# A change to a kernel

A Trainium2 kernel in raw Bass. Each change is traced through the code before it is run; then its result is given, and at the end why.

## The inputs

From the reference program:

~~~python
D_MODEL = 1024
BATCH = 1
SEQ = 512
DEPTH = 1
DEC_BATCH = 8
DEC_SEQ = 4
PAST_LEN = 256
PAGE_SIZE = 128
HEAD_DIM = 64
NSA_HEADS = D_MODEL // 128
NSA_KV_HEADS = 2
DSA_HEADS = D_MODEL // 128
DSA_KV_HEADS = 2
N_NSA_KV = 6
CMP_BLOCK = 32
CMP_STRIDE = 16
CMP_HIDDEN = 2 * HEAD_DIM
SEL_BLOCK = 64
N_SEL = 16
WINDOW = 512
IDX_HEADS = 4
IDX_DIM = 64
DSA_TOPK_MAX = 256
ROPE_THETA = 10000.0
Q_BLOCK = 128
EPS = 1e-6
NEG = -1e30
FORCED_SCORE = 1e4
IN_WIDTHS = (
    NSA_HEADS * HEAD_DIM,
    N_NSA_KV * NSA_KV_HEADS * HEAD_DIM,
    NSA_HEADS * 3,
    NSA_HEADS * HEAD_DIM,
    DSA_HEADS * HEAD_DIM,
    2 * DSA_KV_HEADS * HEAD_DIM,
    IDX_HEADS * IDX_DIM,
    IDX_DIM,
    IDX_HEADS,
    DSA_HEADS * HEAD_DIM,
    2 * D_MODEL,
)
IN_TOTAL = sum(IN_WIDTHS)
kernel_name = 'nsa_dsa_gated_hybrid_step'
_drawn_inputs = setup_inputs
def setup_inputs(seed: int = 0) -> dict:
    key = jax.random.key(seed)
    ks = jax.random.split(key, 20)
    f32 = jnp.float32
    n_pages = PAST_LEN // PAGE_SIZE
    n_used = DEC_BATCH * n_pages
    n_pool = n_used + (n_used + 3) // 4
    wb = min(WINDOW, PAST_LEN)
    width = NSA_HEADS * HEAD_DIM
    def nrm(k, shape, s=1.0):
        return jax.random.normal(k, shape, f32) * s
    page_table = jax.random.permutation(ks[0], n_pool)[:n_used].reshape(DEC_BATCH, n_pages).astype(jnp.int32)
    return {
        'x_prompt': nrm(ks[1], (BATCH, SEQ, D_MODEL)),
        'x_sample': nrm(ks[2], (DEC_BATCH, DEC_SEQ, D_MODEL)),
        'cache_nsa_kv': nrm(ks[3], (DEPTH, n_pool, PAGE_SIZE, 4, NSA_KV_HEADS, HEAD_DIM)),
        'cache_dsa_kv': nrm(ks[4], (DEPTH, n_pool, PAGE_SIZE, 2, DSA_KV_HEADS, HEAD_DIM)),
        'cache_dsa_idx_k': nrm(ks[5], (DEPTH, n_pool, PAGE_SIZE, IDX_DIM)),
        'state_nsa_win_kv': nrm(ks[6], (DEPTH, DEC_BATCH, wb, 2, NSA_KV_HEADS, HEAD_DIM)),
        'page_table': page_table,
        'c_prompt': nrm(ks[7], (BATCH, D_MODEL)),
        'c_sample': nrm(ks[8], (DEC_BATCH, D_MODEL)),
        'norm_g': 1.0 + nrm(ks[9], (DEPTH, D_MODEL), 0.02),
        'w_ada': nrm(ks[10], (DEPTH, D_MODEL, 3 * D_MODEL), 0.5 * D_MODEL ** -0.5),
        'b_ada': nrm(ks[11], (DEPTH, 3 * D_MODEL), 0.01),
        'w_in': nrm(ks[12], (DEPTH, D_MODEL, IN_TOTAL), D_MODEL ** -0.5),
        'cmp_pe': nrm(ks[13], (DEPTH, 2, CMP_BLOCK, HEAD_DIM), 0.1),
        'cmp_w1': nrm(ks[14], (DEPTH, 2, CMP_BLOCK * HEAD_DIM, CMP_HIDDEN), (CMP_BLOCK * HEAD_DIM) ** -0.5),
        'cmp_w2': nrm(ks[15], (DEPTH, 2, CMP_HIDDEN, HEAD_DIM), CMP_HIDDEN ** -0.5),
        'w_up_nsa': nrm(ks[16], (DEPTH, width, D_MODEL), width ** -0.5),
        'w_up_dsa': nrm(ks[17], (DEPTH, DSA_HEADS * HEAD_DIM, D_MODEL), (DSA_HEADS * HEAD_DIM) ** -0.5),
        'w_out': nrm(ks[18], (DEPTH, D_MODEL, D_MODEL), D_MODEL ** -0.5),
        'final_g': 1.0 + nrm(ks[19], (D_MODEL,), 0.02),
    }
def setup_inputs(seed=0):
    import zlib
    import numpy as np
    out = dict(_drawn_inputs(seed))
    spreads = {}
    factors = {'cache_nsa_kv': 4.409,
     'cache_dsa_kv': 2.688,
     'cache_dsa_idx_k': 3.016,
     'norm_g': 2.921,
     'b_ada': 4.218,
     'cmp_pe': 8.0,
     'cmp_w1': 3.86,
     'cmp_w2': 3.099,
     'final_g': 2.84}
    for name, (base, spread) in spreads.items():
        noise = np.random.default_rng([zlib.crc32(name.encode()), seed]).standard_normal(out[name].shape)
        drawn = base * np.exp(spread * noise) if base else spread * noise
        out[name] = jnp.asarray(drawn.astype(out[name].dtype))
    for name, factor in factors.items():
        out[name] = (out[name] * factor).astype(out[name].dtype)
    return out
~~~

## The kernel

This version passes the check below. Parts that the changes do not touch are left out, as marked.

~~~python
# ... lines 1 to 3 stand in the diff
F32 = mybir.dt.float32
F32R = mybir.dt.float32r
I32 = mybir.dt.int32
ALU = mybir.AluOpType
ACT = mybir.ActivationFunctionType
AX = mybir.AxisListType
P = 128
D = 1024
KT = D // P
SEQ = 512
NSEQ, NEW = 8, 4
NS = NSEQ * NEW
TOK = SEQ + NS
PAST = 256
PAGE = 128
NPAGE = PAST // PAGE
NT = 5
HD = 64
TOPK_P, TOPK_S = 128, (PAST + NEW) // 4
NCP, NCS = 31, 15
R_PROMPT, R_PE, R_SAMPLE = (0, 21 * 16), (4 * 16, 25 * 16), 5 * 16
R_BASE = (0, R_SAMPLE)
# ... lines 26 to 35 left out
NQ, NKV, DQ, DKV, IQ, NZ, DZ, MG = 0, 512, 1816, 2328, 2584, 1304, 2908, 3420
T_JOBS = [(IQ, 324), (NKV, 512), (NQ, 512), (DQ, 512), (NKV + 512, 280), (DKV, 256)]
# ... lines 38 to 43 stand in the diff
G_JOBS = [("z", 0), ("z", 1)] + [(k, c) for c in range(2) for k in ("mn", "un", "md", "ud")] + [("y", 0), ("y", 1)]
JOBS = [("T", i) for i in range(6)] + G_JOBS
G_EVAC = {"z": "a", "mn": "a", "md": "a", "un": "v", "ud": "v", "y": "v"}
PIECES = [2 if k in ("un", "ud") else 4 for k, _ in JOBS]
FIRST = [sum(PIECES[:i]) for i in range(len(JOBS) + 1)]
# ... lines 49 to 115 left out
LAST_OF = {owner(u): i for i, u in enumerate(UNITS) if REAL[i]}
# ... lines 117 to 122 left out
def _plan_loads():
# ... lines 124 to 127 left out
    for job, extra in ((1, [("ada", 4, 0)]), (2, []),
                       (3, [("cmpw", 0, 0), ("ada", 4, 1)]),
                       (4, [("cmpw", 1, 0), ("ada", 5, 0)]), (5, [("ada", 5, 1)])):
# ... lines 131 to 133 left out
    LOADS.append(("w", 6, 1))
# ... lines 135 to 140 stand in the diff
CACHED_BEFORE = [("w", 1, 0), ("w", 3, 0), ("cmpw", 1, 0)]
# ... lines 142 to 156 left out
    at = 0
# ... lines 158 to 165 left out
def tables():
# ... lines 167 to 177 left out
    put("mcmp", mc.reshape(P, 128))
# ... lines 179 to 185 stand in the diff
    s4, g, j, tt = p // 32, p % 32 // 16, p % 16 // 4, p % 4
# ... lines 187 to 209 left out
def spread(ap, at, n):
    dims = [list(d) for d in ap.ap]
    return bass.AP(ap.tensor, ap.offset, dims[:at] + [[0, n]] + dims[at:])
def build(nc, a, o):
    ctx = ExitStack()
    with ctx:
        def sb(name, shape, dt=F32, st=ctx):
            return st.enter_context(nc.sbuf_tensor(name, shape, dt))
        def sem(name):
            return ctx.enter_context(nc.semaphore(name))
        tab = sb("tab", [P, NTAB])
        def tb(name, rows=P):
            return tab[0:rows, TAB[name][0]:TAB[name][1]]
        ident = tb("ident")
        hT = [sb(f"hT_{n}", [P, KT, TOK], F32R) for n in ("hi", "lo")]
        stage = [sb(f"stage{i}", [P, 2048]) for i in range(SLOTS)]
# ... lines 226 to 232 stand in the diff
        gT = sb("norm_gT", [P, KT])
        norm = sb("norm_stats", [P, 32])
        stats = sb("softmax_stats", [P, 4, 8])
        pages = sb("page_row", [1, NSEQ * NPAGE], I32)
# ... lines 237 to 243 stand in the diff
        knew = [None] + [sb(f"k_new_{n}", [P, NS], F32, abc) for n in ("slc", "win", "dsa")]
        kni = sb("k_new_idx", [HD, NS], F32, abc)
# ... lines 246 to 249 left out
        V = [None] + [sb(f"v_{n}", [P, NT, P], F32, abc) for n in ("slc", "win", "dsa")]
# ... lines 251 to 254 left out
        ab = ExitStack()
        stg = sb("staging", [P, 3, NT * 512], F32, ab)
        rope_b = sb("rope_b", [P, 2, 512], F32, ab)
# ... lines 258 to 261 left out
        relu_s = sb("relu_dots_sample", [P, NKS], F32, ab)
# ... lines 263 to 268 stand in the diff
        probT = sb("probT", [P, 2, 2, SEQ], F32, c_only)
# ... lines 270 to 280 left out
        sg2 = sb("sig_d", [P, 4, TOK], F32, d)
        mt = sb("merged", [P, 4, TOK], F32, d)
        yb = sb("y", [P, NT, D], F32, d)
        fgb = sb("final_g", [P, D], F32, d)
        gateP = sb("gate_prompt", [P, D], F32, d)
# ... lines 286 to 292 left out
        pe32 = aT[0:32, P:2 * P]
# ... lines 294 to 300 stand in the diff
        bank = [psum[:, i, :] for i in range(8)]
        in_tab, in_tab2, in_c, in_small, in_w2, in_cached = sem("in_tab"), sem("in_tab2"), sem("in_c"), sem("in_small"), sem("in_w2"), sem("in_cached")
        in_x = [sem(f"in_x{t}") for t in range(NT)]
# ... lines 304 to 311 left out
        small_made = sem("small_made")
        mod_done, mod_copied = sem("mod_done"), sem("mod_copied")
# ... lines 314 to 324 stand in the diff
        pt_done, pt_act, pt_dve = sem("pt_done"), sem("pt_act"), sem("pt_dve")
        pv_done, o_copied = sem("pv_done"), sem("o_copied")
        oS_laid, oS_turned = sem("oS_laid"), sem("oS_turned")
        g_done, g_act, g_dve = sem("g_done"), sem("g_act"), sem("g_dve")
        z_mul, oz_hi, oz_lo = sem("z_mul"), sem("oz_hi"), sem("oz_lo")
        m_made, mT_hi, mT_lo = sem("m_made"), sem("mT_hi"), sem("mT_lo")
        in_fg, in_xy = sem("in_fg"), sem("in_xy")
        gate_spread, gate_done, gate_made = sem("gate_spread"), sem("gate_done"), sem("gate_made")
        y_sum, y_sq, y_ms, y_root, y_out = sem("y_sum"), sem("y_sq"), sem("y_ms"), sem("y_root"), sem("y_out")
        def arrived(eng, key):
            i = LOAD_AT[key]
# ... lines 336 to 345 stand in the diff
            eng.wait_ge(aux_act if e == "a" else aux_dve, sum(x[3] == e for x in AUX[:i + 1]))
# ... lines 347 to 350 left out
        G0 = 6
        POOL_SPLITS = FIRST[G0]
        GA, GV = [0], [0]
        for kind, _ in G_JOBS:
# ... lines 355 to 357 left out
        def g_read(eng, g, t):
            if G_EVAC[G_JOBS[g][0]] == "a":
                eng.wait_ge(g_act, GA[g] + t + 1)
# ... lines 361 to 367 stand in the diff
                each = blocks_of(job)
                if t % each == each - 1:
# ... lines 370 to 379 stand in the diff
            return x.rearrange("p (h n) -> p h n", h=2)
# ... lines 381 to 385 left out
        def piece(n):
            job = max(j for j in range(len(JOBS)) if FIRST[j] <= n)
            q = n - FIRST[job]
            w = T_JOBS[JOBS[job][1]][1] if JOBS[job][0] == "T" else 512
            return ("w", job, q // 2), q % 2, w
# ... lines 391 to 401 left out
        def blocks_of(job):
            return 2 if JOBS[job][0] in ("un", "ud") else 1
# ... lines 404 to 410 stand in the diff
            return x.rearrange("p (j g d) -> p g j d", g=2, j=4)
# ... lines 412 to 458 left out
        def _(sp):
# ... lines 460 to 485 left out
            for i, key in enumerate(LOADS):
# ... lines 487 to 490 left out
                if former is not None:
# ... lines 492 to 497 stand in the diff
                st = ring[s]
# ... lines 499 to 547 left out
        def _(pool):
# ... lines 549 to 551 left out
            pool.memset(kzi[:, :, :], 0.0)
# ... lines 553 to 562 stand in the diff
                if n >= 2:
# ... lines 564 to 569 left out
            for job in range(6):
                if job == 1:
                    pool.dma_start(o["win_s"][0, :, 0:PAST - NEW].rearrange("s w x g d -> s (w x g d)"),
                                   a["state_nsa_win_kv"][0, :, NEW:PAST].rearrange("s w x g d -> s (w x g d)"))\
                        .then_inc(stored["old"], 16)
                for n in before_evac(job):
# ... lines 576 to 605 stand in the diff
                    continue
                kind, b, _, t = (*unit, 0)[:4]
# ... lines 608 to 610 left out
                if kind == "P":
                    n = NCP if b == CMP else P * (t + 1)
                    for g in range(2):
                        pool.tensor_scalar(prob[:, u % 4, g, 0:n], prob[:, u % 4, g, 0:n], s[:, 6 + g:7 + g], 1.0,
                                           ALU.mult, ALU.mult).then_inc(scaled, 1)
                else:
# ... lines 617 to 624 stand in the diff
            for name in ("idx", "kv", "dkv", "win"):
                pool.wait_ge(stored[name], 32)
            pool.wait_ge(stored["old"], 16)
        @block.tensor
        def _(pe):
            mm = pe.matmul
            def three(out, left, right, first, last, **kw):
                mm(out, left[0], right[0], start=first, stop=False, skip_group_check=True)
                mm(out, left[1], right[0], start=False, stop=False, skip_group_check=True)
                return mm(out, left[0], right[1], start=False, stop=last, skip_group_check=True)
# ... lines 635 to 679 left out
            for w in range(2):
                for k in range(KT):
                    last = mm(bank[7][:, 16 * (w * KT + k):16 * (w * KT + k) + 9],
                              mod[:, D * w + P * k:D * w + P * k + P], tb("gsel"), start=True, stop=True)
# ... lines 684 to 689 stand in the diff
                    q = n - FIRST[job]
                    _, _, w = piece(n)
                    if job == 0:
                        pe.wait_ge(h_lo, H_ORDER.index(2 * q + 1) + 1)
# ... lines 694 to 723 stand in the diff
                        residual_gate(q)
            def residual_gate(q):
                if q == 0:
# ... lines 727 to 729 left out
                    for k in range(KT):
                        mm(bank[5 + k // 4][:, P * (k % 4):P * (k % 4) + P], gate_p[:, k, :], ident, start=True, stop=True)
# ... lines 732 to 738 stand in the diff
                g = job - G0
# ... lines 740 to 766 left out
            def stg_tile(buf, t):
                return stg[0:rows(t), buf, 512 * t:512 * t + 512]
# ... lines 769 to 772 left out
            def aux(slot):
                for i, (at, kind, n, _) in enumerate(AUX):
# ... lines 775 to 789 left out
                    elif kind == "qi":
                        pe.wait_ge(roped, NT * (J_IDX + 1))
                        last = turn_tiles(out, lambda t: stg_tile(0, t)[:, P * n:P * n + P])
# ... lines 793 to 804 stand in the diff
                        pe.wait_ge(roped, NT * (job + 1))
# ... lines 806 to 809 left out
                    elif kind == "ikT":
                        pe.wait_ge(in_cached, 16 * 16)
                        for m in range(4):
# ... lines 813 to 819 stand in the diff
                            mm(out[:, 0:PAST], iqz[:, P * s:P * s + P], ikTs[:, s, :],
# ... lines 821 to 831 left out
                    elif kind in ("q", "qs"):
# ... lines 833 to 839 stand in the diff
                            return stg_tile(buf, t)[:, P * j:P * j + P]
# ... lines 841 to 848 stand in the diff
                        src = cached[:, :].rearrange("p (s r c) -> p s r c", s=NSEQ, r=2)
# ... lines 850 to 881 left out
                    elif kind == "cvs":
                        for x in range(8):
                            at = 16 * (8 * n + x)
                            last = mm(out[0:NCS, HD * x:HD * x + HD], aT[:, at:at + NCS], w2[:, 1, :],
                                      start=True, stop=True)
                    elif kind == "selx":
                        pe.wait_ge(sel_made, 1)
# ... lines 889 to 895 stand in the diff
            pe.wait_ge(in_tab2, 16)
            for job in range(G0):
                token_major(job, hT)
            def keys(b, t):
                return NCP if b == CMP else P * (t + 1)
            def bank_free(h):
                if h < 4:
                    pe.wait_ge(t_dve, NT * (G0 - 1) + h + 1)
                    return
                u = max(i for i in range(len(UNITS)) if AT[i] <= h - 4)
                if UNITS[u][0] in "KT":
                    pe.wait_ge(exped if h - 4 > AT[u] else masked, SIG[u] + 1)
                else:
                    pe.wait_ge(exped, SIG[u] + h - 4 - AT[u] + 1)
            def scores(u):
# ... lines 911 to 914 left out
                if kind in "PS" and b == DSA:
# ... lines 916 to 922 stand in the diff
                    bank_free(AT[u] + 1)
                    pe.transpose(out[1][:, 0:NS], stg_tile(STG[J_DKV], 4)[:, 0:P], ident[0:NS, 0:NS]).then_inc(s_done, 1)
                elif kind == "P":
                    j, t = unit[2:]
                    left = qT[PLAIN if b == CMP else ROT if b < DSA else DSAQ][:, j, P * t:P * t + P]
# ... lines 928 to 943 left out
                else:
                    T = unit[2]
# ... lines 946 to 1043 left out
        def _(act):
# ... lines 1045 to 1047 left out
            def tell(s):
                told[id(s)] = told.get(id(s), 0) + 1
                latest[:] = [s, told[id(s)]]
                return s, 1
# ... lines 1052 to 1054 left out
            def link(ins):
                ins.then_inc(*tell(act_step))
                own()
# ... lines 1058 to 1088 left out
            for i, k in enumerate(H_ORDER):
# ... lines 1090 to 1095 stand in the diff
                if job == J_KV:
                    act.wait_ge(x_turned, KT + 1)
                if job == J_NQ:
                    act.wait_ge(ab_done, 1)
                if job == J_DKV:
# ... lines 1101 to 1113 stand in the diff
                        A(st[:, 384:512], ps[:, 384:512], ACT.Copy)
# ... lines 1115 to 1213 left out
            for job in range(G0, len(JOBS)):
# ... lines 1215 to 1246 left out
                if kind == "y":
                    for n in before_evac(job):
# ... lines 1249 to 1264 stand in the diff
        @block.vector
        def _(dve):
            told = {}
            latest = []
            def tell(s):
                told[id(s)] = told.get(id(s), 0) + 1
                latest[:] = [s, told[id(s)]]
                return s, 1
# ... lines 1273 to 1275 left out
            def link(ins):
                ins.then_inc(*tell(dve_step))
                own()
# ... lines 1279 to 1332 left out
            def read_tiles(job):
# ... lines 1334 to 1339 left out
                if job == J_DQ:
                    dve.wait_ge(stored["kv"], 32)
# ... lines 1342 to 1350 stand in the diff
                    own()
# ... lines 1352 to 1354 left out
                    ra = stg[0:r, STG[job], 512 * t + c0:512 * t + c0 + HD * H]
# ... lines 1356 to 1362 stand in the diff
                        x, ra, rb = (y.rearrange("p (h d) -> p h d", h=H) for y in (x, ra, rb))
                        cos, sin = (spread(y, 1, H) for y in (cos, sin))
# ... lines 1365 to 1367 left out
            def aux(slot):
                for i, (at, kind, n, e) in enumerate(AUX):
# ... lines 1370 to 1373 left out
                    if kind == "dots":
                        d = DOTS.index(n)
# ... lines 1376 to 1382 stand in the diff
                        stt(out=score[:, t - 1, 0:m], in0=relu_d[:, d % 2, 0:m], scalar=iw[:, t, h:h + 1], in1=acc,
                            op0=ALU.mult, op1=ALU.add).then_inc(*tell(score_added))
# ... lines 1385 to 1394 stand in the diff
                        continue
# ... lines 1396 to 1414 left out
                    elif kind == "grow":
                        link(tt(gtmp[:, :], src[:, 0:24], tb("headmask"), ALU.mult))
# ... lines 1417 to 1432 stand in the diff
                link(dve.max(top8[0:n, :], row))
# ... lines 1434 to 1451 left out
            for job in range(G0):
# ... lines 1453 to 1457 left out
                    rounds(2, 4)
# ... lines 1459 to 1465 stand in the diff
            def mask_max(u):
# ... lines 1467 to 1491 left out
                else:
                    T = UNITS[u][2]
# ... lines 1494 to 1584 left out
            for job in range(G0, len(JOBS)):
# ... lines 1586 to 1591 left out
                for t in range(4 if kind != "y" else 0):
# ... lines 1593 to 1603 left out
                    elif kind in ("un", "ud"):
# ... lines 1605 to 1611 left out
                        tt(part(dst, t), product(job, t), part(gate, t), ALU.mult).then_inc(*tell(g_dve))
                        if kind == "ud":
# ... lines 1614 to 1619 stand in the diff
                if kind == "y":
                    for n in before_evac(job):
                        split_lo(n)
                        if job == len(JOBS) - 2 and n == FIRST[job] + 2:
# ... lines 1624 to 1661 stand in the diff
                    for n in after_evac(job):
# ... lines 1663 to 1680 left out
    for name, shape in OUTPUTS:
# ... lines 1682 to 1685 left out
~~~

## The check

Each version is built for the chip and then run in the instruction-level simulator with its race detector on. The run must end, and the outputs must be finite and agree with the reference within bounds. A version can fail by a data race, a semaphore race, a deadlock, NaN or inf, wrong values, a read of memory that it has not written, or a refusal by the build. The simulator fills memory that was never written with NaN and refuses most reads of bytes that still belong to an earlier tile.

## Change 1, to the kernel above

~~~diff
--- before.py
+++ after.py
@@ -1,3 +1,4 @@
+import math
 from contextlib import ExitStack
 import concourse.bass as bass
 from concourse import mybir
@@ -38,6 +39,7 @@
 J_IDX, J_KV, J_NQ, J_DQ, J_WIN, J_DKV = range(6)
 ROPED = [(0, 5), (256, 2), (0, 8), (0, 8), (0, 2), (0, 2)]
 STG = [0, 1, 0, 1, 2, 0]
+BY_QUARTERS = (J_IDX, J_NQ, J_DQ)
 ACT_READS = [1, 1, 1, 0, 1, 1]
 CMP, SLC, WIN, DSA = range(4)
 PLAIN, ROT, DSAQ = range(3)
@@ -135,6 +137,8 @@
     for job in range(7, len(JOBS)):
         weights(job)
 _plan_loads()
+TILES = (4, 0, 1, 2, 3)
+SAMPLED = [i for i, x in enumerate(JOBS) if x[0] in "Ty"]
 SLOTS = 2
 FIRST_SLOTS, N_FIRST = 4, 8
 H_ORDER = [0, 1, KT, *range(2, KT)]
@@ -179,7 +183,7 @@
     inv = np.float32(10000.0) ** (-np.arange(32, dtype=np.float32) / np.float32(32))
     pos = np.zeros((NT, P), np.float32)
     pos[:4] = np.arange(SEQ).reshape(4, P)
-    pos[4, :NS] = PAST + np.arange(NS) % NEW
+    pos[4] = PAST + p % NEW
     ang = (pos[:, :, None] * inv).astype(np.float32).transpose(1, 0, 2).astype(np.float64)
     put("cos", np.concatenate([np.cos(ang), np.cos(ang)], 2).reshape(P, 320))
     put("sin", np.concatenate([-np.sin(ang), np.sin(ang)], 2).reshape(P, 320))
@@ -226,7 +230,9 @@
         whl = [[sb(f"w_{n}{i}", [P, 2, 512], F32R) for i in range(2)] for n in ("hi", "lo")]
         cT = sb("cT", [P, KT, 32])
         gateT = sb("gateT", [P, KT, 9])
-        bada = sb("b_ada", [6, 512])
+        mS = sb("b_ada_merged_samples", [P, KT, 2 * NS])
+        bada = mS[0:6, :, :].rearrange("p k n -> p (k n)")
+        mS = mS[:, :, 0:NS]
         gates = sb("gates", [P, NT, 24])
         grow = sb("gate_rows", [P, 2, 3])
         gtmp = sb("gate_tmp", [P, 24])
@@ -237,7 +243,7 @@
         top8 = sb("top8", [P, 8])
         abc = ExitStack()
         qT = [sb(f"qT_{n}", [P, 4, SEQ], F32, abc) for n in ("plain", "rot", "dsa")]
-        qTi = sb("qT_idx", [P, 2, TOK], F32, abc)
+        qTi = sb("qT_idx", [P, 2, SEQ], F32, abc)
         cached = sb("cached", [P, 2048], F32, abc)
         kT = [None, sb("kT_slc", [P, SEQ], F32, abc), cached[:, 0:SEQ], cached[:, SEQ:2 * SEQ]]
         kzi = sb("kz_idx", [P, 2, SEQ], F32, abc)
@@ -263,6 +269,7 @@
         iw = sb("idx_w", [P, NT, 4], F32, ab)
         iwr = sb("idx_w_rows", [P, 1], F32, ab)
         AB = sb("mod_AB", [P, 2, KT, 9], F32, ab)
+        hS = sb("h_samples", [P, KT, NS], F32, ab)
         ab.close()
         c_only = ExitStack()
         oT = sb("oT", [P, 8, TOK], F32, c_only)
@@ -294,7 +301,7 @@
         ikTs = rTs[0:HD]
         iqz = qT[DSAQ][0:HD, 0:2, :].rearrange("p j n -> p (j n)")
         iqa = qT[DSAQ][0:HD, 2, 0:P]
-        gateS = sg2[:, :, :].rearrange("p a n -> p (a n)")[0:NS, 0:D]
+        gateS = sg2[:, :, :].rearrange("p a n -> p (a n)")[:, 0:2 * P]
         gate_p = zs[:, :, :].rearrange("p a n -> p (a n)")[:, 0:D].rearrange("p (k n) -> p k n", k=KT)
         mod_part = relu_d[:, 0, :]
         psum = ctx.enter_context(nc.psum_tensor("psum", [P, 8, 512], F32))
@@ -314,11 +321,11 @@
         ab_done, ab_made = sem("ab_done"), sem("ab_made")
         squared, ms_made, rooted, xn_made = sem("squared"), sem("ms_made"), sem("rooted"), sem("xn_made")
         x_turned, h_made, h_hi, h_lo = sem("x_turned"), sem("h_made"), sem("h_hi"), sem("h_lo")
-        t_done, t_dve, t_act = sem("t_done"), sem("t_dve"), sem("t_act")
+        t_done, t_dve, t_act, q_done = sem("t_done"), sem("t_dve"), sem("t_act"), sem("q_done")
         roped = sem("roped")
         aux_done, aux_act, aux_dve = sem("aux_done"), sem("aux_act"), sem("aux_dve")
         score_added = sem("score_added")
-        iq_laid, sdots_weighted, sel_made = sem("iq_laid"), sem("sdots_weighted"), sem("sel_made")
+        sdots_weighted, sel_made = sem("sdots_weighted"), sem("sel_made")
         stored = {n: sem(f"stored_{n}") for n in ("idx", "kv", "dkv", "win", "old", "y")}
         s_done, masked, exped = sem("scores_done"), sem("masked"), sem("exped")
         r_made, scaled = sem("r_made"), sem("scaled")
@@ -336,10 +343,24 @@
             eng.wait_ge(loaded[slot(i)], 16 * sum(dmas_of(LOADS[k]) for k in range(i + 1) if slot(k) == slot(i)))
         def staged(key):
             return ring[slot(LOAD_AT[key])]
+        def stg_quarters(buf):
+            return stg[:, buf, 4 * 512:4 * 512 + P]
+        def sample_parts(job, w):
+            if JOBS[job][0] == "y" or job == J_KV:
+                return [(q, 0, w[:, P * q:P * q + P]) for q in range(4)]
+            if job == J_IDX:
+                return [(h, 0, w[:, HD * h:HD * h + HD]) for h in range(4)] + [(h, HD, w[:, 256:324]) for h in range(4)]
+            if job in (J_NQ, J_DQ):
+                pairs = w.rearrange("p (g j d) -> p j g d", g=2, j=4)
+                return [(j, 0, pairs[:, j]) for j in range(4)]
+            parts = [(0, 0, w[:, 0:P]), (1, 0, w[:, P:2 * P])]
+            return parts + ([(2, 0, w[:, 256:280])] if job == J_WIN else [])
         def rows(t):
             return NS if t == 4 else P
         def act_tiles(job, t):
-            return 5 * sum(ACT_READS[:job]) + (t + 1 if ACT_READS[job] else 0)
+            return 5 * sum(ACT_READS[:job]) + (place(t) + 1 if ACT_READS[job] else 0)
+        def place(t):
+            return TILES.index(t)
         def aux_wait(eng, kind, n):
             i = AUX_AT[(kind, n)]
             e = AUX[i][3]
@@ -361,7 +382,7 @@
             else:
                 eng.wait_ge(g_dve, GV[g] + t + 1)
         def g_signals(g):
-            return sum({"y": 4, "un": 2, "ud": 2}.get(k, 0) for k, _ in G_JOBS[:g])
+            return sum({"y": 3, "un": 2, "ud": 2}.get(k, 0) for k, _ in G_JOBS[:g])
         def tile_ready(eng, job, t):
             g = job - G0
             if g >= 0 and G_JOBS[g][0] != "y":
@@ -370,10 +391,12 @@
                     eng.wait_ge(piece_used, FIRST[job] + t // each + 1)
                 else:
                     eng.wait_ge(g_done, g_signals(g) + t // 2 + 1)
-            elif t == NT - 1:
+            elif t == 4:
+                eng.wait_ge(q_done, SAMPLED.index(job) + 1)
+            elif t == 3:
                 eng.wait_ge(piece_used, FIRST[job + 1])
             elif g < 0:
-                eng.wait_ge(t_done, (NT - 1) * job + t + 1)
+                eng.wait_ge(t_done, 3 * job + t + 1)
             else:
                 eng.wait_ge(g_done, g_signals(g) + t + 1)
         def halves(x):
@@ -404,7 +427,7 @@
         def h_part(x, k):
             return x[:, k, 0:SEQ] if k < KT else x[:, :, SEQ:TOK]
         def h_flat(i, k):
-            return rope_b[:, i % 2, :] if k < KT else rope_b[:, i % 2, 0:KT * NS].rearrange("p (k n) -> p k n", k=KT)
+            return rope_b[:, i % 2, :] if k < KT else hS[:, :, :]
         def by_group(x):
             return x.rearrange("p (g j d) -> p g j d", g=2, j=4)
         def by_pair(x):
@@ -492,6 +515,8 @@
                     old = LOADS[former]
                     if old[0] == "w":
                         sp.wait_ge(lo_made, FIRST[old[1]] + 2 * old[2] + 2)
+                        if old[1] in SAMPLED:
+                            sp.wait_ge(q_done, SAMPLED.index(old[1]) + 1)
                     else:
                         sp.wait_ge(pe_freed, PE_LOADS.index(former) + 1)
                 s = slot(i)
@@ -553,10 +578,10 @@
             for q in qS:
                 pool.memset(q[:, :], 0.0)
             pool.memset(iqz, 0.0).then_inc(zeroed, 1)
-            def stores(name, buf, n, prompt, sample):
+            def stores(name, buf, n, m, prompt, sample):
                 pool.dma_start(prompt, stg[:, buf, :].rearrange("p (t n) -> p t n", t=NT)[:, 0:4, n[0]:n[1]])\
                     .then_inc(stored[name], 16)
-                pool.dma_start(sample, stg[0:NS, buf, 4 * 512 + n[0]:4 * 512 + n[1]]).then_inc(stored[name], 16)
+                pool.dma_start(sample, stg[0:NS, buf, 4 * 512 + m[0]:4 * 512 + m[1]]).then_inc(stored[name], 16)
             def split_lo(n):
                 pool.wait_ge(hi_made, n + 1)
                 arrived(pool, piece(n)[0])
@@ -576,30 +601,33 @@
                     if n < POOL_SPLITS:
                         split_lo(n)
                 c0, H = ROPED[job]
-                for t in range(NT):
+                for t in TILES:
                     r = rows(t)
-                    n = NT * job + t
+                    n = NT * job + place(t)
                     dst = stg[0:r, STG[job], 512 * t + c0:512 * t + c0 + HD * H]
+                    rb = rope_b[0:r, n % 2, 0:HD * H]
+                    if t == 4 and job in BY_QUARTERS:
+                        dst, rb = stg_quarters(STG[job]), rope_b[:, n % 2, 0:P]
                     pool.wait_ge(t_dve, n + 1)
-                    pool.tensor_tensor(dst, dst, rope_b[0:r, n % 2, 0:HD * H], ALU.add).then_inc(roped, 1)
+                    pool.tensor_tensor(dst, dst, rb, ALU.add).then_inc(roped, 1)
                 for m in after_evac(job):
                     if m < POOL_SPLITS:
                         split_lo(m)
                 pool.wait_ge(roped, NT * (job + 1))
                 if job == J_IDX:
-                    stores("idx", 0, (256, 320), o["idx_p"][0, 0].rearrange("(t p) c -> p t c", p=P),
+                    stores("idx", 0, (256, 320), (HD, P), o["idx_p"][0, 0].rearrange("(t p) c -> p t c", p=P),
                            o["idx_s"][0].rearrange("s t c -> (s t) c"))
                 elif job == J_KV:
-                    pool.wait_ge(t_act, act_tiles(J_KV, 4))
-                    stores("kv", 1, (0, 512), o["nsa_p"][0, 0].rearrange("(t p) x g d -> p t (x g d)", p=P),
+                    pool.wait_ge(t_act, act_tiles(J_KV, 3))
+                    stores("kv", 1, (0, 512), (0, 512), o["nsa_p"][0, 0].rearrange("(t p) x g d -> p t (x g d)", p=P),
                            o["nsa_s"][0].rearrange("s t x g d -> (s t) (x g d)"))
                 elif job == J_DKV:
-                    pool.wait_ge(t_act, act_tiles(J_DKV, 4))
-                    stores("dkv", 0, (0, 256), o["dsa_p"][0, 0].rearrange("(t p) x g d -> p t (x g d)", p=P),
+                    pool.wait_ge(t_act, act_tiles(J_DKV, 3))
+                    stores("dkv", 0, (0, 256), (0, 256), o["dsa_p"][0, 0].rearrange("(t p) x g d -> p t (x g d)", p=P),
                            o["dsa_s"][0].rearrange("s t x g d -> (s t) (x g d)"))
                 elif job == J_WIN:
-                    pool.wait_ge(t_act, act_tiles(J_WIN, 4))
-                    stores("win", 2, (0, 256), o["win_p"][0, 0].rearrange("(t p) x g d -> p t (x g d)", p=P),
+                    pool.wait_ge(t_act, act_tiles(J_WIN, 3))
+                    stores("win", 2, (0, 256), (0, 256), o["win_p"][0, 0].rearrange("(t p) x g d -> p t (x g d)", p=P),
                            o["win_s"][0, :, PAST - NEW:PAST].rearrange("s t x g d -> s t (x g d)"))
             for u, unit in enumerate(UNITS):
                 if not REAL[u]:
@@ -617,8 +645,8 @@
                     n = NCS if b == CMP else NKS
                     pool.tensor_scalar(prob[:, u % 4, 0, 0:n], prob[:, u % 4, 0, 0:n], s[:, 6:7], 1.0, ALU.mult,
                                        ALU.mult).then_inc(scaled, 1)
-            for t in range(NT):
-                pool.wait_ge(y_out, t + 1)
+            for t in TILES:
+                pool.wait_ge(y_out, place(t) + 1)
                 dst = o["y_s"].rearrange("s t n -> (s t) n") if t == 4 else o["y_p"][0, P * t:P * t + P]
                 pool.dma_start(dst, yb[0:rows(t), t, :]).then_inc(stored["y"], 16)
             pool.wait_ge(stored["y"], 16 * NT)
@@ -684,6 +712,29 @@
             last.then_inc(ab_done, 1)
             turn_x(5)
             turn_x(6)
+            def samples(job):
+                left = hS
+                if JOBS[job] == ("y", 0):
+                    left = mS
+                    pe.wait_ge(mT_lo, KT)
+                    g_read(pe, job - G0 - 1, 2)
+                    g_read(pe, job - G0 - 2, 2)
+                elif JOBS[job] == ("y", 1):
+                    left = mS
+                    g_read(pe, job - G0 - 1, place(4))
+                elif job:
+                    pe.wait_ge(t_dve, NT * (job - 1) + place(4) + 1)
+                _, _, w = piece(FIRST[job])
+                for k in range(KT):
+                    if k % 4 == 0:
+                        arrived(pe, ("w", job, k // 4))
+                    right = staged(("w", job, k // 4))[:, w * (k % 4):w * (k % 4) + w]
+                    for q, at, cols in sample_parts(job, right):
+                        n = math.prod(cols.shape[1:])
+                        out = bank[4][NS * q:NS * q + NS, at:at + n]
+                        last = mm(out if len(cols.shape) == 2 else out.rearrange("p (g d) -> p g d", g=2),
+                                  left[:, k, :], cols, start=(k == 0), stop=(k == KT - 1), skip_group_check=True)
+                last.then_inc(q_done, 1)
             def token_major(job, left):
                 for n in range(FIRST[job], FIRST[job + 1]):
                     pe.wait_ge(lo_made, n + 1)
@@ -694,30 +745,30 @@
                     if JOBS[job] == ("y", 0):
                         pe.wait_ge(mT_lo, 2 * q + 2)
                     final = n == FIRST[job + 1] - 1
-                    for t in range(NT):
-                        r = rows(t)
+                    if q == (3 if JOBS[job] == ("y", 0) else 0) and job:
+                        samples(job)
+                    for t in range(4):
                         if q == 0 and 0 < job < G0:
-                            pe.wait_ge(t_dve, NT * (job - 1) + t + 1)
+                            pe.wait_ge(t_dve, NT * (job - 1) + place(t) + 1)
                         if q == 0 and job == 0:
                             pe.wait_ge(h_made, H_ORDER.index(t) + 1)
-                            if t == 4:
-                                pe.wait_ge(h_lo, H_ORDER.index(KT) + 1)
                         if q == 0 and JOBS[job] == ("y", 0):
                             g_read(pe, job - G0 - 1, t // 2)
                             g_read(pe, job - G0 - 2, t // 2)
                         if q == 0 and JOBS[job] == ("y", 1):
-                            g_read(pe, job - G0 - 1, t)
+                            g_read(pe, job - G0 - 1, place(t))
                         for i in range(2):
                             k = 2 * q + i
-                            last = three(bank[t][0:r, 0:w], [x[:, k, P * t:P * t + r] for x in left],
+                            last = three(bank[t][:, 0:w], [x[:, k, P * t:P * t + P] for x in left],
                                          [w_part(x, n, w)[:, i * w:i * w + w] for x in range(2)],
                                          q == 0 and i == 0, final and i == 1)
-                        if final and t < NT - 1:
+                        if final and t < 3:
                             last.then_inc(t_done if job < G0 else g_done, 1)
                     last.then_inc(piece_used, 1)
                     if q == 0 and job == 0:
                         pe.wait_ge(h_made, H_ORDER.index(KT) + 1)
                         turn_x(7)
+                        samples(0)
                     elif q == 0 and job < G0:
                         aux(job)
                     if JOBS[job] == ("y", 0) and q < 2:
@@ -732,7 +783,8 @@
                 else:
                     pe.wait_ge(gate_made, 1)
                 for k in range(4):
-                    last = mm(bank[7][0:NS, P * k:P * k + P], cT[:, 4 * q + k, :], ident, start=True, stop=True)
+                    last = mm(bank[7][NS * k:NS * k + NS, P * q:P * q + P], cT[:, 4 * q + k, :], ident, start=True,
+                              stop=True)
                 last.then_inc(gate_done, 1)
             def feature_major(job):
                 kind, c = JOBS[job]
@@ -793,12 +845,10 @@
                     elif kind == "ki":
                         last = turn_tiles(out, lambda t: stg_tile(0, t)[:, 256:320], HD)
                     elif kind == "si":
-                        src = stg_tile(0, 4)
-                        pe.transpose(out[:, 0:NS], src[:, 0:P], ident[0:NS, 0:NS])
-                        pe.transpose(out[:, NS:2 * NS], src[:, P:2 * P], ident[0:NS, 0:NS])
-                        last = pe.transpose(out[0:HD, 2 * NS:3 * NS], src[:, 256:320], ident[0:NS, 0:NS])
+                        pe.transpose(out[0:HD, 0:P], stg_quarters(0)[:, 0:HD], ident)
+                        last = pe.transpose(out[0:HD, P:P + NS], stg_quarters(0)[0:NS, HD:P], ident[0:NS, 0:NS])
                     elif kind == "cmpT":
-                        pe.wait_ge(t_act, act_tiles(J_KV, 4))
+                        pe.wait_ge(t_act, act_tiles(J_KV, 3))
                         last = turn_tiles(out, lambda t: stg_tile(1, t)[:, P * n:P * n + P])
                     elif kind in ("k", "kn"):
                         job, c0 = {SLC: (J_KV, 256), DSA: (J_DKV, 0), WIN: (J_WIN, 0)}[n]
@@ -813,7 +863,7 @@
                             at = HD * (4 * n + m)
                             last = pe.transpose(out[0:HD, P * m:P * m + P], cached[:, at:at + HD], ident)
                     elif kind == "sdots":
-                        pe.wait_ge(iq_laid, 1)
+                        aux_wait(pe, "si", 0)
                         for m in range(4):
                             aux_wait(pe, "ikT", m)
                         for s in range(NSEQ):
@@ -833,7 +883,7 @@
                         which, j = n if kind == "q" else (n, 0)
                         job, buf = {PLAIN: (J_NQ, 2), ROT: (J_NQ, 0), DSAQ: (J_DQ, 1)}[which]
                         if which == PLAIN:
-                            pe.wait_ge(t_act, act_tiles(J_NQ, 4))
+                            pe.wait_ge(t_act, act_tiles(J_NQ, 3))
                         else:
                             pe.wait_ge(roped, NT * (job + 1))
                         def pair(t, j):
@@ -841,8 +891,7 @@
                         if kind == "q":
                             last = turn_tiles(out, lambda t: pair(t, j))
                         else:
-                            for j in range(4):
-                                last = pe.transpose(out[:, NS * j:NS * j + NS], pair(4, j), ident[0:NS, 0:NS])
+                            last = pe.transpose(out[:, 0:P], stg_quarters(buf), ident)
                     elif kind == "raw":
                         s, m = n
                         pe.wait_ge(in_cached, 16 * 16 * (s + 2))
@@ -889,7 +938,7 @@
                         last = mm(out[:, 0:NKS], tb("expand", NS)[:, P * n:P * n + P], scoreS[:, :], start=True,
                                   stop=True)
                     elif kind == "grow":
-                        pe.wait_ge(t_act, act_tiles(J_WIN, 4))
+                        pe.wait_ge(t_act, act_tiles(J_WIN, 3))
                         last = mm(out[:, 0:24], tb("expand", NS)[:, P * n:P * n + P], gates[0:NS, 4, :], start=True,
                                   stop=True)
                     last.then_inc(aux_done, 1)
@@ -916,7 +965,7 @@
                     n = UNITS.index(("T", DSA))
                     pe.wait_ge(exped, SIG[n + 1])
                     pe.wait_ge(masked, SIG[n + 1])
-                    pe.wait_ge(t_act, act_tiles(J_DKV, 4))
+                    pe.wait_ge(t_act, act_tiles(J_DKV, 3))
                 if kind == "T":
                     pe.wait_ge(roped, NT * (J_DKV + 1))
                     turn_tiles(out[0], lambda t: stg_tile(STG[J_DKV], t)[:, 0:P]).then_inc(s_done, 1)
@@ -1090,6 +1139,23 @@
                 act.wait_ge(h_made, i + 1)
                 own()
                 A(h_part(hT[0], k), h_flat(i, k), ACT.Copy).then_inc(*tell(h_hi))
+            def read_samples(job, st):
+                quarter = [bank[4][NS * q:NS * q + NS, 0:P] for q in range(4)]
+                if job == J_IDX:
+                    for h in range(4):
+                        last = A(iwr[NS * h:NS * h + NS, :], bank[4][NS * h:NS * h + NS, P + h:P + h + 1], ACT.Copy)
+                elif job == J_KV:
+                    for q in (0, 1, 3):
+                        A(st[:, P * q:P * q + P], quarter[q], ACT.Copy)
+                    last = A(V[SLC][0:NS, 4, :], quarter[3], ACT.Copy)
+                elif job == J_NQ:
+                    last = A(stg_quarters(2), bank[4][:, 0:P], ACT.Copy)
+                else:
+                    A(st[:, P:2 * P], quarter[1], ACT.Copy)
+                    last = A(V[DSA if job == J_DKV else WIN][0:NS, 4, :], quarter[1], ACT.Copy)
+                    if job == J_WIN:
+                        last = A(gates[0:NS, 4, :], quarter[2][:, 0:24], ACT.Sigmoid)
+                return last
             def read_tiles(job):
                 if not ACT_READS[job]:
                     return
@@ -1101,13 +1167,15 @@
                     act.wait_ge(aux_done, aux_last_read(J_NQ))
                 if job == J_WIN:
                     act.wait_ge(aux_done, aux_last_read(J_NQ))
-                for t in range(NT):
+                for t in TILES:
                     r = rows(t)
                     tile_ready(act, job, t)
                     own()
                     ps = bank[t][0:r, :]
                     st = stg[0:r, STG[job], 512 * t:512 * t + 512]
-                    if job == J_IDX:
+                    if t == 4:
+                        last = read_samples(job, st)
+                    elif job == J_IDX:
                         last = A(iw[0:r, t, :], ps[:, 320:324], ACT.Copy)
                     elif job == J_KV:
                         A(st[:, 0:256], ps[:, 0:256], ACT.Copy)
@@ -1249,16 +1317,17 @@
                         split_hi(n)
                     for i in range(NT + c):
                         if i < NT:
-                            r = rows(i)
+                            t = TILES[i]
+                            r = rows(t)
                             act.wait_ge(y_sum, NT * c + i + 1)
                             own()
-                            A(mt[0:r, 0, 0:512], yb[0:r, i, 512 * c:512 * c + 512], ACT.Square,
-                              accum_out=norm[0:r, 2 * i + c:2 * i + c + 1]).then_inc(*tell(y_sq))
+                            A(mt[0:r, 0, 0:512], yb[0:r, t, 512 * c:512 * c + 512], ACT.Square,
+                              accum_out=norm[0:r, 2 * t + c:2 * t + c + 1]).then_inc(*tell(y_sq))
                         if c and i:
-                            t = i - 1
+                            t = TILES[i - 1]
                             r = rows(t)
                             own()
-                            act.wait_ge(y_ms, t + 1)
+                            act.wait_ge(y_ms, i)
                             A(norm[0:r, 18 + t:19 + t], norm[0:r, 12 + t:13 + t], ACT.Sqrt).then_inc(*tell(y_root))
                     for n in after_evac(job):
                         split_hi(n)
@@ -1342,9 +1411,9 @@
                     dve.wait_ge(aux_done, aux_last_read(J_KV))
                 if job in (J_DKV, J_WIN):
                     dve.wait_ge(aux_done, aux_last_read(J_NQ))
-                for t in range(NT):
+                for t in TILES:
                     r = rows(t)
-                    n = NT * job + t
+                    n = NT * job + place(t)
                     tile_ready(dve, job, t)
                     if ACT_READS[job]:
                         dve.wait_ge(t_act, act_tiles(job, t))
@@ -1356,7 +1425,14 @@
                     rb = rope_b[0:r, n % 2, 0:HD * H]
                     cos = tb("cos", r)[:, HD * t:HD * t + HD]
                     sin = tb("sin", r)[:, HD * t:HD * t + HD]
-                    if H == 8:
+                    if t == 4 and (job in BY_QUARTERS or job == J_KV):
+                        at = slice(0, P) if job in BY_QUARTERS else slice(2 * NS, 3 * NS)
+                        x = bank[4][at, 0:P].rearrange("p (h d) -> p h d", h=2)
+                        if job in BY_QUARTERS:
+                            ra, rb = stg_quarters(STG[job]), rope_b[:, n % 2, 0:P]
+                        ra, rb = (y.rearrange("p (h d) -> p h d", h=2) for y in (ra, rb))
+                        cos, sin = (spread(tb(y)[at, HD * t:HD * t + HD], 1, 2) for y in ("cos", "sin"))
+                    elif H == 8:
                         x, ra, rb = by_group(x), by_pair(ra), by_pair(rb)
                         cos, sin = (spread(spread(y, 1, 4), 1, 2) for y in (cos, sin))
                     else:
@@ -1376,7 +1452,7 @@
                         t, h = n
                         m = P * (t + 1)
                         aux_wait(dve, "dots", n)
-                        dve.wait_ge(t_act, act_tiles(J_IDX, 4))
+                        dve.wait_ge(t_act, act_tiles(J_IDX, 3))
                         if d:
                             dve.wait_ge(score_added, d)
                         acc = tb("mrow")[:, SEQ - m:SEQ] if h == 0 else score[:, t - 1, 0:m]
@@ -1385,10 +1461,7 @@
                         continue
                     if kind == "sdots":
                         aux_wait(dve, "sdots", 0)
-                        dve.wait_ge(t_act, act_tiles(J_IDX, 4))
-                        for h in range(4):
-                            x = cp(iwr[NS * h:NS * h + NS, :], iw[0:NS, 4, h:h + 1])
-                        link(x)
+                        dve.wait_ge(t_act, act_tiles(J_IDX, 3))
                         ts(relu_s[:, :], relu_s[:, :], iwr[:, 0:1], None, ALU.mult).then_inc(*tell(sdots_weighted))
                         continue
                     if e != "v":
@@ -1417,16 +1490,11 @@
                         dve.tensor_reduce(grow[:, n, :], gtmp[:, :].rearrange("p (h b) -> p b h", b=3), AX.X, ALU.add)\
                             .then_inc(*tell(aux_dve))
                     elif kind == "si":
-                        cp(qTi[:, :, SEQ:TOK], src[:, 0:2 * NS].rearrange("p (j n) -> p j n", j=2))
-                        cp(kni[:, :], src[0:HD, 2 * NS:3 * NS]).then_inc(*tell(aux_dve))
-                        aux_wait(dve, "si", 0)
                         dve.wait_ge(zeroed, 2)
-                        for h in range(4):
-                            x = qTi[64 * (h % 2):64 * (h % 2) + 64, h // 2, SEQ:TOK]
-                            dst = bass.AP(iqz.tensor, iqz.offset + NS * h, [iqz.ap[0], [P + NEW, NSEQ], [1, NEW]])
-                            cp(dst, x.rearrange("p (s t) -> p s t", s=NSEQ))
-                            y = cp(iqa[:, NS * h:NS * h + NS], x)
-                        y.then_inc(*tell(iq_laid))
+                        cp(kni[:, :], src[0:HD, P:P + NS])
+                        cp(iqa, src[0:HD, 0:P])
+                        dst = bass.AP(iqz.tensor, iqz.offset, [iqz.ap[0], [NS, 4], [P + NEW, NSEQ], [1, NEW]])
+                        cp(dst, src[0:HD, 0:P].rearrange("p (h s t) -> p h s t", h=4, s=NSEQ)).then_inc(*tell(aux_dve))
                     else:
                         moves(kind, n, src, lambda o, x: cp(o, x)).then_inc(*tell(aux_dve))
             def take_top(row, n):
@@ -1459,7 +1527,7 @@
                 elif job > 3:
                     rounds(3, 4)
                 read_tiles(job)
-            dve.wait_ge(t_act, act_tiles(J_WIN, 4))
+            dve.wait_ge(t_act, act_tiles(J_WIN, 3))
             gv = gates[:, 0, :].rearrange("p (h b) -> p h b", b=3)[:, :, 0]
             link(ts(gv, gv, tb("vis"), None, ALU.mult))
             dve.wait_ge(aux_act, sum(x[3] == "a" for x in AUX))
@@ -1614,6 +1682,7 @@
                             own()
                             tt(mt[:, t, :], mt[:, t, :], gate[:, t, :], ALU.add).then_inc(*tell(m_made))
                             own()
+                            cp(mS[:, 4 * c + t, :], mt[:, t, SEQ:TOK])
                             dve.wait_ge(mT_hi, 4 * c + t + 1)
                             tt(mT[1][:, 4 * c + t, :], mt[:, t, :], mT[0][:, 4 * c + t, :].bitcast(F32),
                                ALU.subtract).then_inc(*tell(mT_lo))
@@ -1624,38 +1693,44 @@
                             dve.wait_ge(gate_done, 1)
                             cp(gateP[:, 0:512], bank[5][:, :])
                             cp(gateP[:, 512:1024], bank[6][:, :])
-                            cp(gateS[:, 0:512], bank[7][0:NS, :]).then_inc(*tell(gate_made))
+                            cp(gateS[:, 0:P], bank[7][:, 0:P]).then_inc(*tell(gate_made))
                             dve.wait_ge(gate_done, 2)
-                            link(cp(gateS[:, 512:1024], bank[7][0:NS, :]))
+                            link(cp(gateS[:, P:2 * P], bank[7][:, P:2 * P]))
                     if c == 0:
                         dve.wait_ge(in_xy, 16 * NT)
                     for i in range(NT + 2 * c):
                         if i < NT:
-                            r = rows(i)
-                            tile_ready(dve, job, i)
+                            t = TILES[i]
+                            r = rows(t)
+                            tile_ready(dve, job, t)
                             own()
-                            gate = (gateS if i == 4 else gateP)[0:r, 512 * c:512 * c + 512]
                             tmp = sg[0:r, i % 4, 0:512]
-                            tt(tmp, bank[i][0:r, :], gate, ALU.mult).then_inc(*tell(g_dve))
+                            if t < 4:
+                                x = tt(tmp, bank[t][:, :], gateP[:, 512 * c:512 * c + 512], ALU.mult)
+                            else:
+                                for q in range(4):
+                                    x = tt(tmp[:, P * q:P * q + P], bank[4][NS * q:NS * q + NS, 0:P],
+                                           gateS[NS * q:NS * q + NS, P * c:P * c + P], ALU.mult)
+                            x.then_inc(*tell(g_dve))
                             dve.wait_ge(g_dve, GV[g] + i + 1)
-                            y = yb[0:r, i, 512 * c:512 * c + 512]
+                            y = yb[0:r, t, 512 * c:512 * c + 512]
                             tt(y, y, tmp, ALU.add).then_inc(*tell(y_sum))
                         if c and 0 <= i - 1 < NT:
-                            t = i - 1
+                            t = TILES[i - 1]
                             r = rows(t)
                             own()
-                            dve.wait_ge(y_sq, NT + t + 1)
+                            dve.wait_ge(y_sq, NT + i)
                             link(tt(norm[0:r, 12 + t:13 + t], norm[0:r, 2 * t:2 * t + 1],
                                     norm[0:r, 2 * t + 1:2 * t + 2], ALU.add))
                             ts(norm[0:r, 12 + t:13 + t], norm[0:r, 12 + t:13 + t], 1.0 / D, EPS, ALU.mult, ALU.add)\
                                 .then_inc(*tell(y_ms))
                         if c and i >= 2:
-                            t = i - 2
+                            t = TILES[i - 2]
                             r = rows(t)
                             own()
-                            dve.wait_ge(y_root, t + 1)
+                            dve.wait_ge(y_root, i - 1)
                             link(dve.reciprocal(norm[0:r, 24 + t:25 + t], norm[0:r, 18 + t:19 + t]))
-                            if t == 0:
+                            if i == 2:
                                 dve.wait_ge(in_fg, 16)
                             stt(out=yb[0:r, t, :], in0=yb[0:r, t, :], scalar=norm[0:r, 24 + t:25 + t],
                                 in1=fgb[0:r, :], op0=ALU.mult, op1=ALU.mult).then_inc(*tell(y_out))
~~~

### Trace

1. Hunks in order.
- Import, `BY_QUARTERS`, `TILES = (4, 0, 1, 2, 3)`, `SAMPLED`.
- `pos[4]` fills all 128 rows.
- `mS` takes over the b_ada space; `qTi` shrinks to SEQ; `hS` is new; `gateS` becomes 128 rows by 256.
- New semaphore `q_done`; `iq_laid` removed.
- `stg_quarters`, `sample_parts`, `place`; `tile_ready`, `g_signals`, `h_flat` revised.
- The sp load wait gains `q_done`.
- Pool rope adds and y stores follow TILES; `stores` gains a column range `m` for the sample rows, and its `act_tiles` waits name tile 3.
- PE gains `samples(job)` into bank 4 by 32-row quarters, and the tile loop shrinks to 4.
- The sample gate goes to quarters of bank 7; `si` and `qs` transposes change.
- ACT gets `read_samples`; DVE gets rope by quarters, the `si` layout, the `mS` copy and the y tile by quarters.

2. Tile order and counts. `t_dve` and `roped` indices use `NT * job + place(t)`: tile 4 is first (count 5·job+1) and tile 3 last (5·job+5). `act_tiles(job, 3)` gives place 4, so the full count. `t_done` has 3 signals per job (t = 0, 1, 2), and `3 * job + t + 1` matches. Tile 3 uses `piece_used`, tile 4 `q_done`. In y jobs `g_signals` is 3. The counts agree.

3. Bank 4 reuse between jobs. `samples(job)` waits `t_dve >= NT * (job - 1) + place(4) + 1`, that is 5(job-1)+1, the DVE read of the previous sample tile. DVE itself waited `t_act` for that tile where ACT reads it. For y1 the wait is `g_read(..., 0)`, and the sample tile is the first g_dve signal of y0. These reads are ordered.

4. Operands of `samples`. `hS` and the staged weights are fp32, M = 32, outputs start at partitions 0, 32, 64, 96. `samples(0)` follows `pe.wait_ge(h_made, H_ORDER.index(KT) + 1)`, which covers hS. `mS` is copied by DVE before the `mT_lo` increment, and PE waits `mT_lo, KT`. Writer and reader are named for each.

5. Ring. Can the loader overwrite a staged weight before PE has read it? It now waits `q_done` at `SAMPLED.index(old[1]) + 1`. Is a cycle possible? For y0 the samples run at q = 3; the load of y1 half 0 follows its `q_done`; y1 half 1 takes the slot of y0's second half. No cycle there. For T jobs the exact order of LOADS is left out, so that part stays undecided.

6. Accumulation groups in bank 4. The code is `start=(k == 0)` for every part, with k outermost. Job J_KV: parts (0,0), (1,0), (2,0), (3,0), one group per quadrant. J_NQ and J_DQ: also one per quadrant. DKV and WIN: quadrants 0, 1 and 2, one each. The y jobs: four, one each. For these k = 0 clears only its own quadrant.

7. J_IDX: `[(h, 0, w[:, HD*h:...]) for h in range(4)] + [(h, HD, w[:, 256:324]) for h in range(4)]`. Each quadrant h holds two groups: columns 0:64 (query head h) and 64:132 (key and weights). By hand for h = 0:
- k = 0, part (0, 0): start clears the bits of bank 4 × quadrant 0, writes columns 0:64 and sets their bits.
- k = 0, part (0, 64): start=True again. The Trainium skill's PSUM page states that a first matmul clears the bits over the whole 2 KiB bank on the quadrants it writes, not only its own columns. The bits of columns 0:64 are now clear, their data kept. Columns 64:132 are written and set.
- k = 1, part (0, 0): start=False on clear bits, so it overwrites. The k = 0 product is lost, and the bits are set.
- k = 1, part (0, 64): bits set, so it adds.
- k = 2 to 7: both add.
The result is columns 0:64 = sum over k = 1..7, and columns 64:132 = the full sum. The same holds in quadrants 1, 2 and 3. `skip_group_check=True` skips the group check, and nothing raises an error.

8. Does that value matter? DVE ropes `bank[4][0:128, 0:128]` into `stg_quarters(0)`; `si` transposes `[:, 0:HD]`, and `cp(iqa, ...)` and `iqz` take it. The sample index queries feed `sdots`, relu, weights and a top 65 of about 260. A missing 128 of 1024 features alters the scores by about an eighth of the variance, so the chosen keys change and `y_s` with them. The stored `idx_s` takes columns 64:128, which are complete. Everything stays finite: the region is overwritten by real products.

9. Remaining J_IDX indices. The weight column is 320 + h, and 320 - 256 + 64 = 128, so `bank[4][..., P + h]` is right. The iqz pattern's last element is 96 + 7·132 + 3 = 1023, inside 1024. The queries are laid as 32h + token, as the old code did.

10. Rope on quarters. J_KV key quarter: `slice(2*NS, 3*NS)` is rows 64:96, columns 256:384 of the job, with tables at the same rows, filled by `pos[4] = PAST + p % NEW`; ACT copies q = 0, 1, 3. The destination stg[0:32, 256:384] is covered. J_NQ and J_DQ parts are pair j at quadrant j, and the 128 × 128 transpose yields 32j + token. The layouts match.

11. Gate. Bank 7 rows 32k, columns 128q hold feature block 4q + k. The y tile reads `gateS[NS*q..., P*c...]`, which is block 4c + q, the same numbering. Those matmuls are single (start and stop), so cleared bits do no harm. PSUM and SBUF inputs start in the same quadrant.

12. Weighing. No race or missing writer shows in the printed lines; a T-job ring cycle cannot be settled from them. The loss of the k = 0 term in step 7 is certain on every schedule, silent and finite. Forecast: the run should end with sample outputs off the reference.

Verdict before the run: it gives wrong values (chance of passing: 8 in 100).

### Result

The version failed with a data race.

~~~text
PsumBankConflict: PSUM bank conflict (core 0): PE WRITE(psum) and the earlier DVE READ(psum) both use PSUM bank 4, partitions 0-31, and nothing orders them: the earlier instruction is DVE instruction #26 and engine PE is only synchronized with DVE instructions through #24.
Prior Instruction I-8284 : DVE TensorScalarPtr wait:S[h_lo]>=4 out=[dt.float32@rope_b_set+512:[[1024, 128], [1, 512]]] in=[dt.float32@psum_set+2048:[[4096, 128], [1, 512]], dt.float32@mod_AB_set+108:[[144, 128], [1, 1]], dt.float32@mod_AB_set+36:[[144, 128], [1, 1]]] op0=AluOpType.mult reverse0=False op1=AluOpType.add reverse1=False apply_transpose=False is_tensor_scalar_addr=False is_scalar_tensor_tensor=False is_tensor_tensor_scan=False negate_second_output=False  update:S[h_made]++1
Current Instruction I-2008 :  PE Matmult wait:S[loaded0]>=48 out=[dt.float32@psum_set+2048:[[4096, 32], [1, 64]]] in=[dt.float32@stage0_set:[[2048, 128], [1, 64]], dt.float32@h_samples_set:[[256, 128], [1, 32]]] start_tensor_calc=True stop_tensor_calc=False tile_size=(128, 32) tile_position=(0, 0) 
~~~

## Why change 1 failed

Another version passed the same check. Against the failing version (the hunks that bear on the fault; 3 others are left out):

~~~diff
--- before.py
+++ after.py
@@ -139,6 +139,7 @@
 _plan_loads()
 TILES = (4, 0, 1, 2, 3)
 SAMPLED = [i for i, x in enumerate(JOBS) if x[0] in "Ty"]
+SAMPLES_AT = {0: (2, 2), SAMPLED[-2]: (1, 3)}
 SLOTS = 2
 FIRST_SLOTS, N_FIRST = 4, 8
 H_ORDER = [0, 1, KT, *range(2, KT)]
@@ -712,28 +713,31 @@
             last.then_inc(ab_done, 1)
             turn_x(5)
             turn_x(6)
-            def samples(job):
+            def samples(job, e):
                 left = hS
                 if JOBS[job] == ("y", 0):
                     left = mS
-                    pe.wait_ge(mT_lo, KT)
-                    g_read(pe, job - G0 - 1, 2)
-                    g_read(pe, job - G0 - 2, 2)
+                    pe.wait_ge(mT_lo, 4 * e + 4)
+                    if not e:
+                        g_read(pe, job - G0 - 1, 2)
+                        g_read(pe, job - G0 - 2, 2)
                 elif JOBS[job] == ("y", 1):
                     left = mS
-                    g_read(pe, job - G0 - 1, place(4))
-                elif job:
+                    if not e:
+                        g_read(pe, job - G0 - 1, place(4))
+                elif job and not e:
                     pe.wait_ge(t_dve, NT * (job - 1) + place(4) + 1)
+                elif not job and not e:
+                    pe.wait_ge(h_made, H_ORDER.index(4) + 1)
                 _, _, w = piece(FIRST[job])
-                for k in range(KT):
-                    if k % 4 == 0:
-                        arrived(pe, ("w", job, k // 4))
-                    right = staged(("w", job, k // 4))[:, w * (k % 4):w * (k % 4) + w]
+                arrived(pe, ("w", job, e))
+                for k in range(4 * e, 4 * e + 4):
+                    right = staged(("w", job, e))[:, w * (k % 4):w * (k % 4) + w]
                     for q, at, cols in sample_parts(job, right):
                         n = math.prod(cols.shape[1:])
                         out = bank[4][NS * q:NS * q + NS, at:at + n]
                         last = mm(out if len(cols.shape) == 2 else out.rearrange("p (g d) -> p g d", g=2),
-                                  left[:, k, :], cols, start=(k == 0), stop=(k == KT - 1), skip_group_check=True)
+                                  left[:, k, :], cols, start=(k == 0 and at == 0), stop=(k == KT - 1), skip_group_check=True)
                 last.then_inc(q_done, 1)
             def token_major(job, left):
                 for n in range(FIRST[job], FIRST[job + 1]):
@@ -745,8 +749,9 @@
                     if JOBS[job] == ("y", 0):
                         pe.wait_ge(mT_lo, 2 * q + 2)
                     final = n == FIRST[job + 1] - 1
-                    if q == (3 if JOBS[job] == ("y", 0) else 0) and job:
-                        samples(job)
+                    for e in range(2):
+                        if q == SAMPLES_AT.get(job, (0, 2))[e]:
+                            samples(job, e)
                     for t in range(4):
                         if q == 0 and 0 < job < G0:
                             pe.wait_ge(t_dve, NT * (job - 1) + place(t) + 1)
@@ -768,7 +773,6 @@
                     if q == 0 and job == 0:
                         pe.wait_ge(h_made, H_ORDER.index(KT) + 1)
                         turn_x(7)
-                        samples(0)
                     elif q == 0 and job < G0:
                         aux(job)
                     if JOBS[job] == ("y", 0) and q < 2:
~~~

The call `samples(0)` writes bank 4 under a wait that is too low, and that is the cause. The passing kernel ran tile 4 inside `for t in range(NT)`, where `pe.wait_ge(h_made, H_ORDER.index(t) + 1)` protected bank 4. Change 1 shortens the loop to `range(4)` and calls `samples(0)` after `pe.wait_ge(h_made, H_ORDER.index(KT) + 1)`.

With `H_ORDER = [0, 1, KT, 2, 3, 4, ...]`, that wait is for 3, and the t = 3 wait is for 5. The turned x of k = 4 is the sixth entry, so its reader raises `h_made` to 6. The message shows that reader. Its PSUM offset of 2048 elements is bank 4 (512 per bank), and its `mod_AB` offset of 36 is 4·9. It computes h for k = 4 while PE's first sample matmul writes 32 × 64 at the same bank.

The repair cures this. `samples(0, 0)` now waits `h_made, H_ORDER.index(4) + 1`, which is 6, and `SAMPLES_AT` moves the call to q = 2, replacing the one after `turn_x(7)`.

The deciding rule is in the message and on the skill's PSUM page: TensorE and VectorE on one bank and quadrant must be ordered. A chip would be harmed if they overlap, by `PSUM_COLLISION` and wrong reads. The matmul could also overwrite turned x before it is read.

The trace in hindsight. Step 4 failed. It cited `h_made, H_ORDER.index(KT) + 1` as covering `hS`, which is true of the input, but never asked who last used the output, bank 4. Step 3 looked at bank 4 only "between jobs", so job 0 had no check. The removed `for t in range(NT)` next to the kept `h_made` wait, and the printed `H_ORDER`, give 6 needed against 5 held.

Step 12's "No race or missing writer shows" was therefore wrong.

Step 6 is wrong on DKV: `sample_parts` adds the part in quadrant 2 only for `J_WIN`, so DKV has quadrants 0 and 1 alone. This does not change its conclusion of one group per quadrant.

Step 2's "The counts agree" is also too wide. `bank_free` still waits `NT * (G0 - 1) + h + 1`, while bank h is now read at `place(h)`, one later. For bank 3 that is 29 against 30, likely another missing order.

Step 7's fault stands by the skill's zero-region rule, though no run shows it. The passing version does not have it: it uses `start=(k == 0 and at == 0)`. It would come after the reported race.

To carry over. When a tile leaves a loop whose waits are indexed by the tile, recompute the wait on its output bank as well as on its inputs: find the bank's last reader, including use before the first job, and compare the count held with the count needed.
